# A change to a kernel

A Trainium2 kernel in raw Bass. Each change is traced through the code before it is run; then its result is given, and at the end why.

## The inputs

From the reference program:

~~~python
D_MODEL = 1024
BATCH = 1
SEQ = 128
DEPTH = 2
DEC_BATCH = 1
DEC_SEQ = 256
PAST_LEN = 128
GRID_W = 64
N_EVEN = (DEPTH + 1) // 2
N_ODD = DEPTH // 2
EPS = 1e-6
GN_EPS = 64e-5
ROPE_BASE = 10000.0
Q_BLOCK = 128
H_A = 4
DK_A = 64
DV_A = 128
ALPHA_RANK = 16
GATE_NORM = 16.0
CHUNK = 64
H_B = 8
N_B = 64
W_LORA = 64
A_LORA = 64
G_LORA = 128
H_C = 8
Q_RANK = 256
KV_RANK = 128
NOPE_C = 64
ROPE_C = 32
DV_C = 64
H_D = 4
DH_D = 64
DV_D = 128
N_EXPERTS = 16
N_GROUPS = 4
EXPERTS_PER_GROUP = N_EXPERTS // N_GROUPS
TOP_K = 2
D_FF_EXPERT = 512
MIX_WIDTH = H_A * DV_A + H_B * N_B
EVEN_SPLITS = (H_A * DK_A, H_A * DK_A, H_A * DV_A, H_A * DV_A, 2 * ALPHA_RANK,
               H_B * N_B, H_B * N_B, H_B * N_B, 2 * W_LORA, 2 * A_LORA, G_LORA)
ODD_SPLITS = (Q_RANK, KV_RANK, ROPE_C, H_D * 2 * DH_D, H_D * 2 * DH_D, H_D * DV_D)
EVEN_COLS = sum(EVEN_SPLITS)
ODD_COLS = sum(ODD_SPLITS)
kernel_name = 'hybrid_diffusion_prefix_trunk_step'
~~~

The reference program's inputs, by name, type and shape:

~~~text
x_prompt: float32 [1, 128, 1024]
x_sample: float32 [1, 256, 1024]
state_gla: float32 [1, 1, 2, 4, 64, 128]
state_rwkv: float32 [1, 1, 2, 8, 64, 64]
cache_mla_ckv: float32 [1, 1, 128, 128]
cache_mla_krope: float32 [1, 1, 128, 32]
cache_diff_k: float32 [1, 1, 4, 2, 128, 64]
cache_diff_v: float32 [1, 1, 4, 128, 128]
c: float32 [1, 1024]
c_ctx: float32 [1024]
norm_g: float32 [2, 2, 1024]
w_mod: float32 [2, 1024, 6144]
b_mod: float32 [2, 6144]
ev_w_in: float32 [1, 1024, 3488]
gla_a_up: float32 [1, 2, 16, 256]
gla_a_b: float32 [1, 2, 256]
gla_o_g: float32 [1, 128]
rw_w0: float32 [1, 2, 512]
rw_w2: float32 [1, 2, 64, 512]
rw_a0: float32 [1, 2, 512]
rw_a2: float32 [1, 2, 64, 512]
rw_g2: float32 [1, 128, 512]
rw_kk: float32 [1, 512]
rw_ka: float32 [1, 512]
rw_rk: float32 [1, 8, 64]
rw_gn_g: float32 [1, 512]
rw_gn_b: float32 [1, 512]
ev_w_out: float32 [1, 1024, 1024]
od_w_in: float32 [1, 1024, 1952]
mla_qa_g: float32 [1, 256]
mla_q_up: float32 [1, 256, 768]
mla_kva_g: float32 [1, 128]
mla_kv_up: float32 [1, 128, 1024]
mla_qn_g: float32 [1, 96]
mla_kn_g: float32 [1, 96]
diff_qn_g: float32 [1, 64]
diff_kn_g: float32 [1, 64]
diff_lam: float32 [1, 4, 64]
diff_subln_g: float32 [1, 128]
od_w_out: float32 [1, 1024, 1024]
moe_w_router: float32 [1024, 16]
moe_b_router: float32 [16]
moe_w_gate: float32 [2, 16, 1024, 512]
moe_w_up: float32 [2, 16, 1024, 512]
moe_w_down: float32 [2, 16, 512, 1024]
~~~

## The kernel

This version passes the check below. Parts that the changes do not touch are left out, as marked.

~~~python
import math
from contextlib import ExitStack
import concourse.bass as bass
from concourse import mybir
F32 = mybir.dt.float32
I32 = mybir.dt.int32
ALU = mybir.AluOpType
ACT = mybir.ActivationFunctionType
AX = mybir.AxisListType
P = 128
D = 1024
KD = D // P
TILES = 3
NTOK = TILES * P
# ... lines 15 to 17 left out
NE = 16
FF = 512
KF = FF // P
SLOTS = 3
# ... lines 22 to 42 left out
NX = (2 * NTOK - NE) // P
ROWS = (NE + NX) * P
# ... lines 45 to 62 left out
def bc(ap, axis, n):
    a = ap.unsqueeze(axis)
    shape = list(a.shape)
    shape[axis] = n
    return a.broadcast_to(shape)
def build(nc, io, known):
    seen = {}
    count = {"pe": 0, "act": 0, "dve": 0, "pool": 0}
    with ExitStack() as ctx:
# ... lines 72 to 74 left out
        def sem(name):
            if name not in sems:
                sems[name] = ctx.enter_context(nc.semaphore(name))
            return sems[name]
        for e in count:
            sem(e)
        def tick(engine, *name):
            count[engine] += 1
            if name:
                seen[name] = (engine, count[engine])
            return sem(engine), 1
        def when(*name):
            engine, value = known.get(name, ("pe", 1)) if known is not None else ("pe", 1)
            if known and name not in known:
                raise KeyError(name)
            return sem(engine), value
        def end(engine, stage):
            seen[("end", engine, stage)] = (engine, count[engine])
# ... lines 93 to 98 left out
        PB = ctx.enter_context(nc.psum_tensor("PB", [P, 8, 512], F32))
        cst = sb("cst", NCONST)
        cols = sb("cols", NCOL)
        x = sb("x", TILES * D)
        hT = sb("hT", KD * NTOK)
        ring = sb("ring", SLOTS * CHUNK)
        gate = sb("gate", 2 * 2 * D)
        modT = sb("modT", 2 * 96)
        mulA = sb("mulA", 4 * KD * 2)
        scT = sb("scT", 16)
        small = sb("small", 256)
        brout = sb("brout", 16)
        wrout = sb("wrout", KD * NE)
# ... lines 112 to 114 left out
        Xd = nc.dram_tensor("dispatched", (ROWS, D), F32, kind="Internal").ap()
        Yd = nc.dram_tensor("expert_out", (ROWS, D), F32, kind="Internal").ap()
        arena_words = 26704
        arena = sb("arena", arena_words)
        def C(name, lo=0, n=None):
            s, w = _C[name]
            return cst[:, s + lo:s + (w if n is None else lo + n)]
        xv = x[:, :].rearrange("p (t d) -> p t d", t=TILES)
        hTv = hT[:, :].rearrange("p (k n) -> p k n", k=KD)
# ... lines 124 to 129 stand in the diff
        def carve(at):
            pos = [at]
# ... lines 132 to 140 left out
        oG = take(2 * 512).rearrange("p (t n) -> p t n", t=2)
# ... lines 142 to 158 left out
        aup = take(512)
        w2 = take(512)
# ... lines 161 to 167 stand in the diff
        xn = tokm.rearrange("p (b c) n -> p b (c n)", b=2)
        take = carve(0)
# ... lines 170 to 191 left out
        xb = take(2 * D).rearrange("p (b d) -> p b d", b=2)
        xT = take(2 * D).rearrange("p (b n) -> p b n", b=2)
# ... lines 194 to 196 left out
        yb = take(2 * D).rearrange("p (b d) -> p b d", b=2)
# ... lines 198 to 200 left out
        yg = slots_x[:, 0:6 * D].rearrange("p (c d) -> p c d", c=6)
        assert 2 * D + 2 * FF == TILES * D
        htok = arena[:, 3 * CHUNK + 2 * D:3 * CHUNK + 2 * D + TILES * D].rearrange("p (t d) -> p t d", t=TILES)
# ... lines 204 to 206 left out
            a, w = _M[name]
            return cmoe[:, a:a + w]
# ... lines 209 to 220 stand in the diff
        stream += [("mix", MIX_OOUT + n, ("outp", 1, n)) for n in range(2)]
        where, landed = {}, {}
        cnt = [0] * SLOTS
        for i, (kind, src, name) in enumerate(stream):
            s = (i if i < first else i - first) % SLOTS
            cnt[s] += 1
            where[name], landed[name] = s, 16 * cnt[s]
        w_land = [sem(f"w_landed{s}") for s in range(SLOTS)]
# ... lines 229 to 240 left out
        half = NE // 2
        per = [sum(1 for n in stream[:first] if where[n[2]] == m) for m in range(SLOTS)]
        per1 = [sum(1 for n in stream[first:] if where[n[2]] == m) for m in range(SLOTS)]
        for n in stream[first:]:
            landed[n[2]] += 16 * half
# ... lines 246 to 250 left out
        for l in range(2):
            ring_base = [16 * (per[m] + l * (half + per1[m])) for m in range(SLOTS)]
            base_loop.append(loop(blk, l * NE, 2, [w_land, w_land1], [ring_base, [16 * half * l] * 3],
                                  (x_land, 16 * half * l), (y_st, 16 * half * l + 16)))
            ext = [sem(f"ext{l}_w_landed{m}") for m in range(3)]
# ... lines 256 to 261 stand in the diff
            owner = [None] * SLOTS
            def load(kind, src, name):
                s = where[name]
# ... lines 265 to 267 left out
                dram = io["w_mod"][src[0], src[1]] if kind == "mod" else io["w_mix"][src]
                sp.dma_start(ring[:, s * CHUNK:(s + 1) * CHUNK], dram).then_inc(w_land[s], 16)
# ... lines 270 to 274 left out
            def experts(l):
# ... lines 276 to 289 left out
                n_extra = nc.sync.value_load(xtab[0:1, 7:8], min_val=0, max_val=NX)
                with sp.If(n_extra > 0):
                    X = extra_loop[l]
                    sp.wait_ge(*steps_of(L, "gu", None, NE - 1))
                    sp.wait_ge(*steps_of(L, "dn", None, NE - 1))
                    with sp.Fori(0, NX) as i:
                        e = nc.sync.value_load(xtab[0:1, bass.ds(i, 1)], min_val=0, max_val=NE - 1)
                        weights(X, l, i, 0, 0, e)
                        sp.wait_ge(*steps_of(X, "xT_p", i, -1))
                        sp.dma_start(xb[:, 0, :], Xd[bass.ds(i * P + NE * P, P), :]).then_inc(X["rows"][0][0], 16)
                sp.wait_ge(*when("y_all", l))
            for item in stream[:first]:
                load(*item)
            experts(0)
            for item in stream[first:]:
# ... lines 305 to 307 left out
        def _(pool):
# ... lines 309 to 323 left out
            def late_rows(g):
                meet(pool, "pool", f"units{g}")
                dma(rowsG, io["rows_gain"].partition_broadcast(P), "ld_late")
# ... lines 327 to 335 stand in the diff
                        if v > 1:
                            pool.wait_ge(*when("t1", *w, v - 1))
# ... lines 338 to 348 stand in the diff
                for h in range(4):
                    r = 64 * (h % 2)
# ... lines 351 to 370 left out
            def experts(l):
                meet(pool, "pool", f"mixer{l}")
                dma(cmoe, io["consts_moe"], "ld_cmoe")
                pool.wait_ge(sem("xd_zero"), 32)
                pool.wait_ge(*when("rows", l))
                for t in range(TILES):
                    pool.wait_ge(*when("htok", l, t))
                    for ch in range(2):
                        pool.indirect_dma_start(
                            Xd, bass.IndirectOffsetOnAxis(ap=rows_i[:, 3 * ch + t:3 * ch + t + 1], axis=0),
# ... lines 381 to 383 left out
                with pool.Fori(0, half) as i:
                    for b in range(2):
                        pool.wait_ge(*steps_of(L, "xT_p", i, b - 2))
                        pool.dma_start(xb[:, b, :], Xd[bass.ds(i * 2 * P + b * P, P), :]).then_inc(x_land[b], 16)
                pool.wait_ge(*when("y_all", l))
                for t in range(TILES):
                    for ch in range(2):
                        pool.indirect_dma_start(
                            yg[:, 3 * ch + t, :], None, Yd,
# ... lines 393 to 420 left out
        def _(pe):
            reader = [None] * 8
            def claim(b, *name):
                if reader[b] is not None:
                    pe.wait_ge(*when(*reader[b]))
                reader[b] = name
            def mm(out, lhsT, rhs, start=True, stop=True, **k):
                return nc.tensor.matmul(out, lhsT, rhs, start=start, stop=stop, **k)
            def tp(out, in_, n=P):
                return nc.tensor.transpose(out, in_, ident[0:n, 0:n])
            def chunk_landed(*name):
                pe.wait_ge(w_land[where[name]], landed[name])
                return slot[where[name]]
            def mod_chunk(l, n, bank):
                w = chunk_landed("modp", l, n)
                claim(bank, "modT", l, n)
                for j in range(4):
                    for k in range(KD):
# ... lines 439 to 448 stand in the diff
                    claim(4 + n % 2, "gate", l, n)
                    mm(PB[:, 4 + n % 2, :], C("ones"), xn[:, 0, 512 * (n % 2):512 * (n % 2) + 512])\
# ... lines 451 to 460 left out
            def project(name, tiles, chunks, width):
                bank = 0
                for n in range(chunks):
                    w = chunk_landed(*name, n)
                    ncol = min(512, width - 512 * n)
                    for i, t in enumerate(tiles):
                        claim(bank % 4, *name, "evac", n, i)
                        for k in range(KD):
                            ins = mm(PB[:, bank % 4, 0:ncol], hTv[:, k, t * P:(t + 1) * P], w[:, k, 0:ncol],
                                     k == 0, k == KD - 1)
                        bank += 1
                        ins.then_inc(*tick("pe", *name, "p", n, i))
                    seen[(*name, n)] = ("pe", count["pe"])
# ... lines 474 to 479 left out
            def gla(g, w, combo):
                u = (g, w)
                for i, d in combo:
                    pe.wait_ge(*when("loT", g, i))
                claim(0, "ga_z", *u)
                for i, d in combo:
                    ins = mm(PB[:, 0, 256 * d:256 * d + 256], loT[0:32, i, 3, :], aup[0:32, 256 * d:256 * d + 256])
# ... lines 487 to 491 left out
                for i, d in combo:
                    inc, rest = (C("le"), C("gt")) if d == 0 else (C("ge"), C("lt"))
                    la = tmpE[0][:, 256 * d:256 * d + 256]
                    mm(PB[:, 1, 256 * d:256 * d + 256], inc, la)
                    mm(PB[:, 2, 256 * d:256 * d + 256], rest, la)
                    for j in range(2):
                        ins = mm(PB[:, 3, 4 * d + 2 * j:4 * d + 2 * j + 2], la[:, 128 * j:128 * j + 128], C("half"))
# ... lines 499 to 508 left out
                for d in range(2):
                    pe.wait_ge(*when("gqkT", *u, d))
                    for h in range(4):
                        r, j = 64 * (h % 2), h // 2
                        ins = mm(PB[:, 6 + h % 2, 256 * d + 128 * j:256 * d + 128 * j + 128],
# ... lines 514 to 516 left out
                for i, d in combo:
                    claim(d, "gout", *u, d)
                    for h in range(4):
                        mm(PB[:, d, 128 * h:128 * h + 128], G4[:, h, 128 * d:128 * d + 128],
                           E[:, i, EV + 128 * h:EV + 128 * h + 128], h == 0, False, skip_group_check=True)
                for n in range(2):
                    for i, d in combo:
# ... lines 524 to 526 left out
                        for j in range(2):
                            mm(PB[r:r + CH, d, 256 * j:256 * j + 256], TT[d][:, j, r:r + CH], SG[:, d, j, :],
                               False, n == 1, skip_group_check=True)
                        claim(2 + d, "gS", *u, d, n)
                        for j in range(2):
                            ins = mm(PB[:, 2 + d, 256 * j:256 * j + 256],
# ... lines 533 to 535 left out
            def rwkv(g, i, d):
                u = (g, i, d)
                inc, exc = (C("le"), C("lt")) if d == 0 else (C("ge"), C("gt"))
                r = 64 * d
                claim(d, "r_zw", *u)
                mm(PB[:, d, :], loT[r:r + 64, i, 0, :], w2[r:r + 64, :]).then_inc(*tick("pe", "zw", *u))
                claim(2 + d, "r_za", *u)
                mm(PB[:, 2 + d, :], loT[r:r + 64, i, 1, :], a2[r:r + 64, :]).then_inc(*tick("pe", "zr", *u))
# ... lines 544 to 546 left out
                mm(PB[:, 4, :], inc, lw)
                claim(5, "e_exc", *u)
                mm(PB[:, 5, :], exc, lw)
                claim(6, "e_wc", *u)
                for j in range(4):
                    ins = mm(PB[:, 6, 2 * j:2 * j + 2], lw[:, 128 * j:128 * j + 128], C("half"))
                ins.then_inc(*tick("pe", "rcum", *u))
# ... lines 554 to 559 stand in the diff
                    claim(p, "TT", *u, p)
                    f = (2 * hf + p) * 128
                    for a in range(4):
                        ins = tp(PB[:, p, 128 * a:128 * a + 128], tokm[:, a, f:f + 128])
                    ins.then_inc(*tick("pe", "tT", *u, p))
                for p in range(2):
                    pe.wait_ge(*when("TT", *u, p))
                    T = TT[p]
                    for b in range(2):
                        r = 64 * b
                        claim(2 + 2 * p + b, "G", *u, p)
                        for a in range(2):
                            ins = mm(PB[:, 2 + 2 * p + b, 256 * a:256 * a + 256], T[r:r + 64, 2 + a, :], T[r:r + 64, 0:2, :])
                    ins.then_inc(*tick("pe", "gram", *u, p))
                    for b in range(2):
                        r, bank = 64 * b, (6 if p == 0 else 0) + b
# ... lines 576 to 582 stand in the diff
                            pe.wait_ge(*when("XT0", *u, p))
                        else:
                            pe.wait_ge(*when("X", *u, p, v - 1))
                        pe.wait_ge(*when("LJ", *u, p, v))
                        claim(6 + p, "T1", *u, p, v)
                        for b in range(2):
                            h = 2 * p + b
                            ins = mm(PB[:, 6 + p, 128 * b:128 * b + 128], LJ4[:, h, :], X4[:, h, :])
                        ins.then_inc(*tick("pe", "t1", *u, p, v))
                    for p in range(2):
# ... lines 593 to 595 left out
                        if v < 5:
                            claim(6 + p, "X", *u, p, v)
                            for b in range(2):
                                h = 2 * p + b
                                ins = mm(PB[:, 6 + p, 256 + 128 * b:384 + 128 * b], XT4[:, h, :], T14[:, h, :])
                            ins.then_inc(*tick("pe", "dx", *u, p, v))
                        claim(p, "XT", *u, p, v)
                        for b in range(2):
# ... lines 604 to 611 stand in the diff
                        if n:
                            pe.wait_ge(*when("S", *u, p, 0))
                        claim(2 + p, "RH", *u, p, n)
                        for b in range(2):
                            h = 2 * p + b
                            V = E[:, i, EVB + (4 * hf + h) * 64:EVB + (4 * hf + h + 1) * 64]
                            mm(PB[r:r + CH, 2 + p, 64 * b:64 * b + 64], G4[:, h, 256 + r:256 + r + CH], V, b == 0, False,
                               skip_group_check=True)
                        mm(PB[r:r + CH, 2 + p, 0:128], TT[p][:, 0, r:r + CH], SR[:, d, 2 * hf + p, :], False, True,
                           skip_group_check=True).then_inc(*tick("pe", "rh", *u, p, n))
                    claim(4, "Y", *u, n)
                    for h in range(4):
                        V = E[:, i, EVB + (4 * hf + h) * 64:EVB + (4 * hf + h + 1) * 64]
                        mm(PB[r:r + CH, 4, 64 * h:64 * h + 64], G4[:, h, 384 + r:384 + r + CH], V, h == 0, False,
                           skip_group_check=True)
                    for p in range(2):
                        mm(PB[r:r + CH, 4, 128 * p:128 * p + 128], TT[p][:, 1, r:r + CH], SR[:, d, 2 * hf + p, :],
                           False, False, skip_group_check=True)
                    for p in range(2):
# ... lines 631 to 634 left out
                        for b in range(2):
                            h = 2 * p + b
                            ins = mm(PB[r:r + CH, p, 64 * b:64 * b + 64], XT4[:, h, r:r + CH], RH[:, 64 * h:64 * h + 64],
                                     skip_group_check=True)
                        ins.then_inc(*tick("pe", "uu", *u, p, n))
                    for p in range(2):
                        pe.wait_ge(*when("U", *u, p, n))
                        claim(6 + p, "S", *u, p, n)
                        f = (2 * hf + p) * 128
                        mm(PB[:, 6 + p, 0:128], tokm[r:r + CH, 2, f:f + 128], UU[r:r + CH, 128 * p:128 * p + 128],
                           True, False, skip_group_check=True)
                        mm(PB[:, 6 + p, 0:128], tokm[r:r + CH, 3, f:f + 128], E[r:r + CH, i, EVB + f:EVB + f + 128],
                           False, True, skip_group_check=True).then_inc(*tick("pe", "su", *u, p, n))
                    for h in range(4):
                        ins = mm(PB[r:r + CH, 4, 64 * h:64 * h + 64], G4[:, h, 128 + r:128 + r + CH],
# ... lines 650 to 658 left out
            def even_out(g, i, t):
                pe.wait_ge(sem("ld_late"), 32 * (g + 1))
                claim(5, "omix", g, i)
                mm(PB[:, 5, :], loT[:, i, 2, :], g2w).then_inc(*tick("pe", "gm", g, i))
                mixed_T(("omix", g, i), lambda k: (oG if k < 4 else yR)[:, i, 128 * (k % 4):128 * (k % 4) + 128], t, 0)
# ... lines 664 to 670 left out
            def router(l):
# ... lines 672 to 676 left out
                for t in range(TILES):
                    for k in range(KD):
                        ins = mm(PB[:, 0, 16 * t:16 * t + 16], hTv[:, k, t * P:(t + 1) * P],
                                 wrout[:, 16 * k:16 * k + 16], k == 0, k == KD - 1)
# ... lines 681 to 691 left out
                for t in range(TILES + 1):
                    for q in range(t):
                        ins = mm(PB[:, 1, 16 * t:16 * t + 16], M("ones"), mask[:, 16 * q:16 * q + 16], q == 0,
                                 t == TILES and q == t - 1)
                    if t < TILES:
                        mm(PB[:, 1, 16 * t:16 * t + 16], M("earlier"), mask[:, 16 * t:16 * t + 16], t == 0, True)
# ... lines 698 to 734 left out
            def experts(l):
# ... lines 736 to 755 left out
                with pe.If(n_extra > 0):
                    X = extra_loop[l]
                    for step in ("hT_v", "y_a", "y_v"):
                        pe.wait_ge(*steps_of(L, step, None, NE - 1))
# ... lines 760 to 765 left out
            def odd_keys_queries():
# ... lines 767 to 785 left out
                for kt in range(4):
                    pe.wait_ge(*when("cqT", [0, 3, 1, 2][kt]))
                    for b in range(2):
                        claim(2 + b, "k_raw", kt)
                        ins = mm(PB[:, 2 + b, :], ckT[:, kt, :], kvup[:, 512 * b:512 * b + 512])
# ... lines 791 to 810 left out
            def attend():
# ... lines 812 to 825 left out
                def scores(u):
                    q, kk, vs, n = operands(u)
                    claim(u % 2, "prob", u)
                    mm(PB[:, u % 2, 0:128 * n], q, kk).then_inc(*tick("pe", "sc", u))
# ... lines 830 to 836 left out
                def values(u):
# ... lines 838 to 841 left out
                    for k, v in enumerate(vs):
                        ins = mm(PB[:, 4 + u % 2, 0:w], probT[:, u % 2, k, :], v, k == 0, k == len(vs) - 1)
# ... lines 844 to 858 left out
            pe.wait_ge(*when("scT"))
            for n in range(EARLY_MODS):
                mod_chunk(0, n, n % 2)
            norm(0, 0)
            for g, tiles in enumerate(((0,), (1, 2))):
# ... lines 864 to 877 left out
                    lora_T(g, i)
                for w, combo in enumerate(COMBOS[g]):
# ... lines 880 to 887 stand in the diff
                for i, t in enumerate(tiles):
                    even_out(g, i, t)
                end("pe", f"out_g{g}")
            for l in range(2):
# ... lines 892 to 904 left out
                project(("outp", l), (0, 1, 2), 2, D)
# ... lines 906 to 911 left out
        def _(act):
            def step(ins, *name):
                ins.then_inc(*tick("act", *name))
                act.wait_ge(sem("act"), count["act"])
# ... lines 916 to 942 left out
            def gla(g, w):
# ... lines 944 to 948 left out
                fn(t1, t1, ACT.Ln, "ln", *u, bias=1.0)
# ... lines 950 to 957 left out
            def rwkv(g, i, d):
# ... lines 959 to 968 left out
                for hf in range(2):
                    w = (g, i, d, hf)
                    act.wait_ge(*when("tT", *w, 0))
                    if hf:
# ... lines 973 to 1000 left out
            def store(L, i, c, b, row):
# ... lines 1002 to 1006 left out
                act.dma_start(Yd[row, :], yb[:, b, :]).then_inc(L["stores"][0][b], 16)
            def experts(l):
# ... lines 1009 to 1018 left out
                for n in (NE - 2, NE - 1):
                    store(L, None, n, n % 2, slice(n * P, (n + 1) * P))
                n_extra = nc.scalar.value_load(xtab[0:1, 7:8], min_val=0, max_val=NX)
                with act.If(n_extra > 0):
                    X = extra_loop[l]
                    for b in range(2):
                        act.wait_ge(*loads_of(L, y_st[b], L["stores"][1], None, NE - 2 + b))
                    with act.Fori(0, NX) as i:
                        rows_copy(X, i, 0, 0)
                        silu(X, i, 0, 0)
                        store(X, i, 0, 0, bass.ds(i * P + NE * P, P))
                    act.wait_ge(*loads_of(X, X["stores"][0][0], X["stores"][1], None, NX - 1))
                for b in range(2):
                    act.wait_ge(*loads_of(L, y_st[b], L["stores"][1], None, NE - 2 + b))
                fn(small[:, 254:255], small[:, 75:76], ACT.Copy, "y_all", l)
# ... lines 1034 to 1046 stand in the diff
                    fn(E[:, i, EGL:EGL + 128], E[:, i, EGL:EGL + 128], ACT.Sigmoid, "lora", g, i)
                    root("kk", g, i)
                for w, combo in enumerate(COMBOS[g]):
                    gla(g, w)
                    for i, d in combo:
# ... lines 1052 to 1056 left out
            for l in range(2):
# ... lines 1058 to 1089 left out
                for t in range(TILES):
# ... lines 1091 to 1094 left out
                    seen[("htok", l, t)] = ("act", count["act"])
# ... lines 1096 to 1099 left out
        def _(dve):
            V = nc.vector
            def step(ins, *name):
                ins.then_inc(*tick("dve", *name))
                dve.wait_ge(sem("dve"), count["dve"])
# ... lines 1105 to 1113 left out
            def red(out, a, *name, op=ALU.add):
                step(V.tensor_reduce(out, a, AX.X, op), *name)
            def rstd(n, scale, eps, *name):
                ts(small[:, 0:n], small[:, 0:n], scale, eps, ALU.mult, ALU.add, "var", *name)
# ... lines 1118 to 1120 left out
            def mod_chunk(l, n, bank):
                dve.wait_ge(*when("modp", l, n))
                tt(modTv[:, l, 4 * n:4 * n + 4, :], PB[:, bank, 0:8].rearrange("p (j c) -> p j c", c=2),
                   bc(cols[:, COL_BM + 48 * l + 4 * n:COL_BM + 48 * l + 4 * n + 4], 2, 2), ALU.add, "modT", l, n)
                for s in range(2):
                    if n == 6 * s + 3:
# ... lines 1127 to 1137 stand in the diff
                        dve.wait_ge(*when("spread", l, n - 2))
                    col = modTv[:, l, 24 * s + 16 + 4 * h:24 * s + 20 + 4 * h, c]
                    tt(xn[:, 0, 512 * h:512 * h + 512].rearrange("p (j n) -> p j n", j=4), bc(ident, 1, 4), bc(col, 2, P),
# ... lines 1141 to 1144 left out
            def gate_copy(l, n):
                s, c, h = n // 4, n // 2 % 2, n % 2
                dve.wait_ge(*when("spread", l, n))
                cp(gatev[:, c, s, 512 * h:512 * h + 512], PB[:, 4 + n % 2, :], "gate", l, n)
            def norm(l, s):
                cp(small[:, 72:73], small[:, 70:71], "norm_in", l, s)
                dve.wait_ge(*when("sq", l, s, TILES - 1))
                r = rstd(TILES, 1.0 / D, EPS, "norm", l, s)
# ... lines 1153 to 1156 left out
                for t in range(TILES):
                    cond = 0 if t == 0 else 1
                    dve.wait_ge(*when("xnT", l, s, t, 0))
                    for k in range(4):
                        ts(hTv[:, k, t * P:(t + 1) * P], PB[:, 6, 128 * k:128 * k + 128],
                           mulAv[:, l, s, k, cond:cond + 1], modTv[:, l, 24 * s + k, cond:cond + 1],
                           ALU.mult, ALU.add, *(("hT", l, s, t, 0) if k == 3 else ()))
# ... lines 1164 to 1174 left out
            def prepare(g, i):
# ... lines 1176 to 1185 left out
                tt(h8(kk), h8(kk), bc(r, 2, 64), ALU.mult)
# ... lines 1187 to 1189 left out
            def gla(g, w, combo, done):
# ... lines 1191 to 1193 left out
                tt(la, PB[:, 0, :], R(rowsE, "gla_a_b"), ALU.add, "ga_z", *u)
                dve.wait_ge(*when("ln", *u))
                stt(la, la, 0.0, t1, ALU.min, ALU.subtract, "la", *u)
                dve.wait_ge(*when("g_exp", *u))
                for i, d in combo:
# ... lines 1199 to 1206 left out
                for d in range(2):
                    m = C("le") if d == 0 else C("ge")
                    for b in range(2):
                        tt(G4[:, b:4:2, 128 * d:128 * d + 128],
                           PB[:, 6 + b, 256 * d:256 * d + 256].rearrange("p (j n) -> p j n", j=2), bc(m, 1, 2),
                           ALU.mult, *(("gatt", *u) if b and d else ()))
                for n in range(2):
                    for i, d in combo:
                        c = n if d == 0 else 1 - n
                        dve.wait_ge(*when("gu", *u, d, n))
                        tt(tmpE[1].rearrange("p (j n) -> p j n", j=2), PB[:, 2 + d, :].rearrange("p (j n) -> p j n", j=2),
                           bc(C("bdg"), 1, 2), ALU.mult)
                        for j in range(2):
                            q = 16 + 4 * d + 2 * j + c
                            stt(SG[:, d, j, :], SG[:, d, j, :], small[:, q:q + 1],
                                tmpE[1][:, 256 * j:256 * j + 256], ALU.mult, ALU.add, *(("gS", *u, d, n) if j else ()))
                for i, d in combo:
                    if i not in done:
                        cp(oG[:, i, :], PB[:, d, :], "gout", *u, d)
                        done.add(i)
                    else:
                        tt(oG[:, i, :], oG[:, i, :], PB[:, d, :], ALU.add, "gout", *u, d)
            def rwkv(g, i, d, first):
# ... lines 1230 to 1232 left out
                tt(tmpE[0], PB[:, d, :], R(rowsE, "rw_w0", 512 * d, 512), ALU.add, "r_zw", *u)
                dve.wait_ge(*when("zr", *u))
                tt(tmpE[1], PB[:, 2 + d, :], R(rowsE, "rw_a0", 512 * d, 512), ALU.add, "r_za", *u)
# ... lines 1236 to 1240 left out
                stt(tokm[:, 3, :], tmpE[1], -1.0, R(rowsE, "rw_ka"), ALU.add, ALU.mult)
                stt(tokm[:, 3, :], tokm[:, 3, :], 1.0, kb, ALU.add, ALU.mult)
                tt(tokm[:, 3, :], tokm[:, 3, :], tmpE[2], ALU.mult, "tokm", *u)
                lvl, lvl_t = (C("lvl0"), C("lvl1")) if d == 0 else (C("lvl1"), C("lvl0"))
                strict = cst[:, _C["lt" if d == 0 else "gt"][0]:_C["lt" if d == 0 else "gt"][0] + 256]
                for hf in range(2):
                    w = (g, i, d, hf)
                    dve.wait_ge(*when("tT", *w, 1))
                    cp(TB.rearrange("p a n -> p (a n)"), PB[:, 1, :], "TT", *w, 1)
                    for p in range(2):
                        h = slice(2 * p, 2 * p + 2)
                        dve.wait_ge(*when("gram", *w, p))
                        tt(G4[:, h, :].rearrange("p h (a n) -> p (h a) n", a=2),
                           PB[:, 2 + 2 * p:4 + 2 * p, :].rearrange("p h (a n) -> p (h a) n", a=2),
                           bc(strict, 1, 4), ALU.mult, "G", *w, p)
                        dve.wait_ge(*when("gramL", *w, p))
                        b0 = 6 if p == 0 else 0
                        tt(T14[:, h, :], PB[:, b0:b0 + 2, 0:128], bc(lvl_t[:, 0:128], 1, 2), ALU.mult, "X0", *w, p)
# ... lines 1259 to 1265 stand in the diff
                            if v < 5:
                                dve.wait_ge(*when("dx", *w, p, v))
                                tt(X4[:, h, :], X4[:, h, :], PB[:, 6 + p, 256:512].rearrange("p (h n) -> p h n", h=2),
                                   ALU.subtract, "X", *w, p, v)
# ... lines 1270 to 1277 stand in the diff
                        for p in range(2):
                            dve.wait_ge(*when("rh", *w, p, n))
                            ts(RH[r:r + CH, 128 * p:128 * p + 128], PB[r:r + CH, 2 + p, 0:128], -1.0, None, ALU.mult, None,
                               "RH", *w, p, n)
                        for p in range(2):
                            j = 2 * hf + p
                            dve.wait_ge(*when("su", *w, p, n))
                            tmp = SG_tmp[:, 128 * p:128 * p + 128]
                            tt(tmp, SR[:, d, j, :], PB[:, 6 + p, 0:128], ALU.add)
                            stt(SR[:, d, j, :], tmp, small[:, 32 + 2 * j + c:33 + 2 * j + c], C("bdr"), ALU.mult, ALU.mult,
                                "S", *w, p, n)
                        dve.wait_ge(*when("yy", *w, n))
                        yo = yR[r:r + CH, i, 256 * hf:256 * hf + 256]
                        if first:
# ... lines 1292 to 1297 stand in the diff
                tt(tmp, o, o, ALU.mult)
                red(small[:, 0:4], h8(tmp, 4))
                r = rstd(4, 1.0 / 128, EPS, "og", g, i)
                tt(h8(o, 4), h8(o, 4), bc(r, 2, 128), ALU.mult)
                tt(h8(o, 4), h8(o, 4), bc(R(rowsG, "gla_o_g"), 1, 4), ALU.mult)
# ... lines 1303 to 1306 left out
                tt(h8(y), h8(y), bc(small[:, 8:16], 2, 64), ALU.subtract)
# ... lines 1308 to 1310 left out
                tt(h8(y), h8(y), bc(r, 2, 64), ALU.mult)
                tt(y, y, R(rowsG, "rw_gn_g"), ALU.mult)
                tt(y, y, R(rowsG, "rw_gn_b"), ALU.add)
                tt(h8(tmp), h8(E[:, i, EVB:EVB + 512]), bc(bon[:, i, :], 2, 64), ALU.mult)
                tt(y, y, tmp, ALU.add)
# ... lines 1316 to 1322 left out
            def residual(l):
                bank = 0
                for n in range(2):
                    for t in range(TILES):
# ... lines 1327 to 1331 left out
                        tt(xs, xs, tmp, ALU.add)
                        bank += 1
            def route(l):
# ... lines 1335 to 1346 left out
                tie = bc(C("tie").rearrange("p (e j) -> p e j", e=4), 1, 12)
                dve.wait_ge(sem("ld_router"), 32)
                dve.wait_ge(*when("scores", l))
                tt(v16(sel), v16(s), bc(brout[:, :], 1, TILES), ALU.add)
                tt(v44(c1), bc(v4(sel), 2, 4), bc(v4(sel), 3, 4), ALU.is_gt)
                tt(v44(c2), bc(v4(sel), 2, 4), bc(v4(sel), 3, 4), ALU.is_equal)
                tt(v44(c2), v44(c2), tie, ALU.mult)
                tt(c1, c1, c2, ALU.add)
# ... lines 1355 to 1358 left out
                tt(v44(c1[:, 0:48]), bc(v4(gsc), 2, 4), bc(v4(gsc), 3, 4), ALU.is_gt)
                tt(v44(c2[:, 0:48]), bc(v4(gsc), 2, 4), bc(v4(gsc), 3, 4), ALU.is_equal)
                tt(v44(c2[:, 0:48]), v44(c2[:, 0:48]), tie[:, 0:TILES], ALU.mult)
                tt(c1[:, 0:48], c1[:, 0:48], c2[:, 0:48], ALU.add)
                red(grank[:, 0:12], c1[:, 0:48].rearrange("p (g j) -> p g j", j=4))
                ts(grank[:, 0:12], grank[:, 0:12], 0.5, None, ALU.is_lt, None)
                tt(v4(mask), v4(mask), bc(grank[:, 0:12], 2, 4), ALU.mult, "mask", l)
# ... lines 1366 to 1368 left out
                tt(v16(gw), v16(gw), bc(rec[:, 0:TILES], 2, 16), ALU.mult)
                dve.wait_ge(sem("ld_cmoe"), 16 * (l + 1))
                tri = M("tri16").rearrange("p (e j) -> p e j", e=16)
                tt(big.rearrange("p (t e j) -> p t e j", t=TILES, e=16), bc(v16(mask), 2, 16), bc(tri, 1, TILES), ALU.mult)
# ... lines 1373 to 1380 left out
                tt(xbk, xbk, ov, ALU.add)
                tt(big[:, 0:256].rearrange("p (e j) -> p e j", e=16), bc(xbk, 1, 16), tri, ALU.mult)
                red(off, big[:, 0:256].rearrange("p (e j) -> p e j", e=16))
                tt(cum, off, xbk, ALU.add)
                ts(ov, off, float(CAP), float((NE - 1) * P), ALU.mult, ALU.add)
# ... lines 1386 to 1420 left out
            def experts(l):
# ... lines 1422 to 1437 left out
                with dve.If(n_extra > 0):
                    X = extra_loop[l]
                    for b in range(2):
                        dve.wait_ge(*loads_of(L, y_st[b], L["stores"][1], None, NE - 2 + b))
# ... lines 1442 to 1471 left out
            def odd_prepare():
# ... lines 1473 to 1509 left out
                for kt in range(4):
# ... lines 1511 to 1517 left out
                    cp(hv[:, :, 64:96], bc(kr, 1, 8))
# ... lines 1519 to 1545 left out
            def attend():
# ... lines 1547 to 1558 left out
                def out(u):
# ... lines 1560 to 1569 left out
                    else:
                        tt(rec, rec, small[:, 62:63], ALU.mult)
                        stt(o, PB[:, 4 + u % 2, 0:128], rec, o, ALU.mult, ALU.add, "ov", u)
# ... lines 1573 to 1588 left out
            step(V.memset(zeros, 0.0), "zeros")
# ... lines 1590 to 1594 left out
            for n in range(EARLY_MODS):
                mod_chunk(0, n, n % 2)
            norm(0, 0)
# ... lines 1598 to 1604 stand in the diff
                    step(V.memset(RH, 0.0))
                    step(V.memset(UU, 0.0))
                else:
# ... lines 1608 to 1621 left out
                done, done_y = set(), set()
                for w, combo in enumerate(COMBOS[g]):
                    gla(g, w, combo, done)
# ... lines 1625 to 1632 stand in the diff
                        dve.wait_ge(*when("state_out_p", d))
                        cp(stg[:, d, :], PB[:, d, :], "state_out", d)
# ... lines 1635 to 1656 left out
def constants():
# ... lines 1658 to 1660 left out
    c = np.zeros((P, NCONST), np.float32)
# ... lines 1662 to 1678 left out
    put("one", 1.0)
    m = np.zeros((P, NMOE), np.float32)
    for name, v in (("earlier", a < b), ("ones", 1.0), ("row0", np.arange(NE) * P), ("extra", np.arange(80) // 16),
# ... lines 1682 to 1696 left out
def layout(i):
    import numpy as np
    def blocks(w):
        n = -(-w.shape[1] // 512) * 512
        w = np.concatenate([w, np.zeros((w.shape[0], n - w.shape[1]), w.dtype)], 1) if n != w.shape[1] else w
        return w.reshape(KD, P, n // 512, 512).transpose(2, 1, 0, 3).reshape(n // 512, P, CHUNK)
# ... lines 1703 to 1706 left out
    a["x"] = np.concatenate([i["x_prompt"].reshape(1, P, D), i["x_sample"].reshape(2, P, D)], 0)
# ... lines 1708 to 1711 left out
    for l in range(2):
        for m, n in enumerate(("moe_w_gate", "moe_w_up")):
            a[f"w_moe{l}{m}"] = i[n][l].reshape(NE, KD, P, FF).transpose(0, 2, 1, 3).reshape(NE, P, CHUNK)
        a[f"w_moe{l}2"] = i["moe_w_down"][l].reshape(NE, KF, P, D).transpose(0, 2, 1, 3).reshape(NE, P, CHUNK)
# ... lines 1716 to 1721 left out
    a["w_router"] = i["moe_w_router"].reshape(KD, P, NE).transpose(1, 0, 2).reshape(P, KD * NE)
# ... lines 1723 to 1755 left out
~~~

## The check

Each version is built for the chip and then run in the instruction-level simulator with its race detector on. The run must end, and the outputs must be finite and agree with the reference within bounds. A version can fail by a data race, a semaphore race, a deadlock, NaN or inf, wrong values, a read of memory that it has not written, or a refusal by the build. The simulator fills memory that was never written with NaN and refuses most reads of bytes that still belong to an earlier tile.

## Change 1, to the kernel above

~~~diff
--- before.py
+++ after.py
@@ -124,6 +124,9 @@
         slot = [ring[:, s * CHUNK:(s + 1) * CHUNK].rearrange("p (k n) -> p k n", k=KD) for s in range(SLOTS)]
         slot_dn = [ring[:, s * CHUNK:(s + 1) * CHUNK].rearrange("p (k n) -> p k n", k=KF) for s in range(SLOTS)]
         gatev = gate[:, :].rearrange("p (c s d) -> p c s d", c=2, s=2)
+        msum = gate[:, 0:2 * D].rearrange("p (b c n) -> p b c n", b=2, c=2)
+        mprod = gate[:, 2 * D:3 * D].rearrange("p (c n) -> p c n", c=2)
+        zeros = gate[:, 3 * D:4 * D]
         modTv = modT[:, :].rearrange("p (l j c) -> p l j c", l=2, c=2)
         mulAv = mulA[:, :].rearrange("p (l s k c) -> p l s k c", l=2, s=2, c=2)
         ident = C("ident")
@@ -161,7 +164,6 @@
         a2 = take(512)
         rowsG = tokm.rearrange("p a n -> p (a n)")[:, 0:NROW_G]
         g2w = tokm[:, 3, :]
-        zeros = oG.rearrange("p t n -> p (t n)")
         TT = (TA, TB)
         tmpE = X4.rearrange("p h n -> p (h n)"), XT4.rearrange("p h n -> p (h n)"), T14.rearrange("p h n -> p (h n)")
         stg = G4
@@ -209,12 +211,14 @@
         def R(rows, name, lo=0, n=None):
             s, w = _R[name]
             return rows[:, s + lo:s + (w if n is None else lo + n)]
-        EARLY_MODS = 4
-        mods_in = [[(0, n) for n in range(EARLY_MODS, 12)], [(1, n) for n in range(12)]]
+        EARLY_MODS, PIECES, LEVELS = 4, 14, 5
+        later = [(0, n) for n in range(EARLY_MODS, 12)] + [(1, n) for n in range(12)]
+        in_group0 = 4 * PIECES // KD
+        mods_in = [later[:in_group0], later[in_group0:]]
         stream = [("mod", (0, n), ("modp", 0, n)) for n in range(EARLY_MODS)]
         for g in range(2):
             stream += [("mix", MIX_EIN + n, ("ein", g, n)) for n in range(7)]
-            stream += [("mod", ln, ("modp", *ln)) for ln in mods_in[g]]
+            stream += [("mod", ln, ("msum", *ln)) for ln in mods_in[g]]
         stream += [("mix", MIX_EOUT + n, ("outp", 0, n)) for n in range(2)]
         first = len(stream)
         stream += [("mix", MIX_OIN + n, ("oin", n)) for n in range(4)]
@@ -256,6 +260,11 @@
             extra_loop.append(loop(steps(f"ext{l}"), 0, 1, [ext], [[0] * 3],
                                    ([sem(f"ext{l}_x_landed")], 0), ([sem(f"ext{l}_y_stored")], 16)))
         COMBOS = [[((0, 0), (0, 1))], [((0, 0), (1, 1)), ((1, 0), (0, 1))]]
+        def summed_before(g, i, d, hf):
+            h = 4 * g + 2 * [u for combo in COMBOS[g] for u in combo].index((i, d)) + hf
+            return later[PIECES * max(h - 1, 0) // KD:PIECES * h // KD]
+        def summed_last(g):
+            return later[PIECES * 3 // KD:in_group0] if g == 0 else later[PIECES * 11 // KD:]
         block = ctx.enter_context(nc.Block())
         @block.sync
         def _(sp):
@@ -327,9 +336,30 @@
                 dma(g2w, io["rw_g2"], "ld_late")
             nc.gpsimd.memset(SG, 0.0).then_inc(*tick("pool", "SG0"))
             nc.gpsimd.memset(SR, 0.0).then_inc(*tick("pool", "SR0"))
-            def level_blocks(g, i, d, hf):
+            def mod_piece(e):
+                if e >= KD * len(later):
+                    return
+                m, k = e // KD, e % KD
+                w = slot[where[("msum", *later[m])]]
+                if k == 0:
+                    pool.wait_ge(w_land[where[("msum", *later[m])]], landed[("msum", *later[m])])
+                    if m > 1:
+                        pool.wait_ge(*when("modp", *later[m - 2]))
+                acc = msum[:, m % 2, :, :]
+                out = mprod if k else acc
+                if summed:
+                    pool.wait_ge(sem("pool"), summed[-1])
+                nc.gpsimd.tensor_tensor(out, bc(w[:, k, :], 1, 2), bc(scT[:, 2 * k:2 * k + 2], 2, 512), ALU.mult)                    .then_inc(*tick("pool"))
+                if k:
+                    pool.wait_ge(sem("pool"), count["pool"])
+                    nc.gpsimd.tensor_tensor(acc, acc, mprod, ALU.add)                        .then_inc(*tick("pool", *(("msum", *later[m]) if k == KD - 1 else ())))
+                summed.append(count["pool"])
+            summed = []
+            def level_blocks(g, i, d, hf, e):
                 lvl = C("lvl0") if d == 0 else C("lvl1")
                 for v in range(1, 6):
+                    if v > 1:
+                        mod_piece(e + v - 2)
                     for p in range(2):
                         w = (g, i, d, hf, p)
                         pool.wait_ge(*when("G", *w))
@@ -338,11 +368,16 @@
                         nc.gpsimd.tensor_tensor(LJ4[:, 2 * p:2 * p + 2, :], G4[:, 2 * p:2 * p + 2, 0:128],
                                                 bc(lvl[:, 128 * v:128 * v + 128], 1, 2), ALU.mult)\
                             .then_inc(*tick("pool", "LJ", *w, v))
+                for k in range(LEVELS - 1, PIECES):
+                    mod_piece(e + k)
             def units(g):
+                e = PIECES * 4 * g
                 for combo in COMBOS[g]:
                     for i, d in combo:
                         for hf in range(2):
-                            level_blocks(g, i, d, hf)
+                            level_blocks(g, i, d, hf, e)
+                            e += PIECES
+            pool.wait_ge(*when("scT"))
             units(0)
             late_rows(0)
             for d in range(2):
@@ -439,10 +474,14 @@
                         ins = mm(PB[:, bank, 2 * j:2 * j + 2], w[:, k, 128 * j:128 * j + 128], scT[:, 2 * k:2 * k + 2],
                                  k == 0, k == KD - 1)
                 ins.then_inc(*tick("pe", "modp", l, n))
-            fill = [list(m) for m in mods_in]
-            def filler(g):
-                if fill[g]:
-                    mod_chunk(*fill[g].pop(0), 5)
+            def mod_columns(l, n):
+                pe.wait_ge(*when("msum", l, n))
+                claim(5, "modT", l, n)
+                for j in range(4):
+                    for c in range(2):
+                        ins = mm(PB[:, 5, 2 * j + c:2 * j + c + 1], msum[:, later.index((l, n)) % 2, c, 128 * j:128 * j + 128],
+                                 C("one"))
+                ins.then_inc(*tick("pe", "modp", l, n))
             def spread_gates(l):
                 for n in range(8):
                     pe.wait_ge(*when("diag", l, n))
@@ -554,6 +593,8 @@
                 pe.wait_ge(*when("tokm", *u))
                 for hf in range(2):
                     rwkv_half(g, i, d, hf)
+                    for ln in summed_before(g, i, d, hf):
+                        mod_columns(*ln)
             def rwkv_half(g, i, d, hf):
                 u = (g, i, d, hf)
                 for p in range(2):
@@ -576,7 +617,6 @@
                         claim(bank, "X0", *u, p)
                         ins = mm(PB[:, bank, 0:128], T[r:r + 64, 0, :], T[r:r + 64, 2, :])
                     ins.then_inc(*tick("pe", "gramL", *u, p))
-                filler(g)
                 for v in range(1, 6):
                     for p in range(2):
                         if v == 1:
@@ -604,8 +644,6 @@
                             h = 2 * p + b
                             ins = mm(PB[:, p, 128 * b:128 * b + 128], T14[:, h, :], XT4[:, h, :])
                         ins.then_inc(*tick("pe", "dxt", *u, p, v))
-                    if v == 3:
-                        filler(g)
                 for n, c in enumerate((0, 1) if d == 0 else (1, 0)):
                     r = CH * c
                     for p in range(2):
@@ -880,8 +918,8 @@
                     gla(g, w, combo)
                     for i, d in combo:
                         rwkv(g, i, d)
-                while fill[g]:
-                    filler(g)
+                for ln in summed_last(g):
+                    mod_columns(*ln)
                 end("pe", f"units{g}")
                 if g == 0:
                     states_T("state_out", lambda d, j: SR[:, d, j, :], ("S", 0, 0, 1, 1, 1, 1))
@@ -1034,13 +1072,14 @@
             act.wait_ge(sem("ld_const"), 32)
             fn(scT[:, :], cols[:, COL_C:COL_C + 16], ACT.Silu, "scT")
             norm(0, 0)
-            act.wait_ge(*when("zeros"))
-            act.dma_start(Xd.rearrange("(b p) d -> p b d", p=P), bc(zeros, 1, NE + NX)).then_inc(sem("xd_zero"), 16)
-            act.dma_start(Yd[NE * P:ROWS, :].rearrange("(b p) d -> p b d", p=P), bc(zeros, 1, NX)).then_inc(sem("xd_zero"), 16)
             for g, tiles in enumerate(((0,), (1, 2))):
                 if g:
                     meet(act, "act", "out_g0")
                 copies(("ein", g), tiles, 7, EVEN, E)
+                if g == 0:
+                    act.wait_ge(*when("zeros"))
+                    act.dma_start(Xd.rearrange("(b p) d -> p b d", p=P), bc(zeros, 1, NE + NX)).then_inc(sem("xd_zero"), 16)
+                    act.dma_start(Yd[NE * P:ROWS, :].rearrange("(b p) d -> p b d", p=P), bc(zeros, 1, NX)).then_inc(sem("xd_zero"), 16)
                 for i in range(len(tiles)):
                     act.wait_ge(*when("e_ready", g, i))
                     fn(E[:, i, EWL:EWL + 128], E[:, i, EWL:EWL + 128], ACT.Tanh)
@@ -1127,11 +1166,9 @@
                         ng = bc(cols[:, COL_NG + 8 * (2 * l + s):COL_NG + 8 * (2 * l + s) + 8], 2, 2)
                         stt(mulAv[:, l, s, :, :], modTv[:, l, 24 * s + 8:24 * s + 16, :], 1.0, ng, ALU.add, ALU.mult,
                             "mulA", l, s)
-            fill = [list(m) for m in mods_in]
-            def filler(g):
-                if fill[g]:
-                    mod_chunk(*fill[g].pop(0), 5)
             def spread_gates(l):
+                if l == 0:
+                    dve.wait_ge(sem("xd_zero"), 32)
                 for n in range(8):
                     s, c, h = n // 4, n // 2 % 2, n % 2
                     if n > 1:
@@ -1259,7 +1296,6 @@
                         tt(X4[:, h, :], bc(ident, 1, 2), T14[:, h, :], ALU.subtract)
                         tt(T14[:, h, :], G4[:, h, 0:128], bc(lvl[:, 0:128], 1, 2), ALU.mult)
                         tt(XT4[:, h, :], bc(ident, 1, 2), T14[:, h, :], ALU.subtract, "XT0", *w, p)
-                    filler(g)
                     for v in range(1, 6):
                         for p in range(2):
                             h = slice(2 * p, 2 * p + 2)
@@ -1270,8 +1306,6 @@
                             dve.wait_ge(*when("dxt", *w, p, v))
                             tt(XT4[:, h, :], XT4[:, h, :], PB[:, p, 0:256].rearrange("p (h n) -> p h n", h=2),
                                ALU.subtract, "XT", *w, p, v)
-                        if v == 4:
-                            filler(g)
                     for n in range(2):
                         c = (n, 1 - n)[d]
                         r = CH * c
@@ -1292,6 +1326,8 @@
                             cp(yo, PB[r:r + CH, 4, 0:256], "Y", *w, n)
                         else:
                             tt(yo, yo, PB[r:r + CH, 4, 0:256], ALU.add, "Y", *w, n)
+                    for ln in summed_before(g, i, d, hf):
+                        mod_chunk(*ln, 5)
             def even_out(g, i):
                 dve.wait_ge(sem("ld_late"), 32 * (g + 1))
                 o, y, tmp = oG[:, i, :], yR[:, i, :], tmpE[0]
@@ -1598,7 +1634,6 @@
             for g, tiles in enumerate(((0,), (1, 2))):
                 copies(("ein", g), tiles, 7, EVEN, E)
                 if g == 0:
-                    dve.wait_ge(sem("xd_zero"), 32)
                     dve.wait_ge(sem("ld_even"), 16 * 5)
                     dve.wait_ge(*when("SG0"))
                     dve.wait_ge(*when("SR0"))
@@ -1625,8 +1660,8 @@
                     for i, d in combo:
                         rwkv(g, i, d, i not in done_y)
                         done_y.add(i)
-                while fill[g]:
-                    filler(g)
+                for ln in summed_last(g):
+                    mod_chunk(*ln, 5)
                 end("dve", f"units{g}")
                 if g == 0:
                     for d in range(2):
~~~

### Trace

1. Hunks in order.
 - Views: `msum` = gate[0:2D], `mprod` = gate[2D:3D], `zeros` = gate[3D:4D]. The old `zeros` view over `oG` goes.
 - Constants `EARLY_MODS, PIECES, LEVELS = 4, 14, 5`, the list `later`, and `in_group0`. Stream names of the 20 later chunks become ("msum", l, n).
 - `summed_before` and `summed_last` choose which chunks PE and DVE finish, and where.
 - Pool: `mod_piece`, called inside and after `level_blocks`; a wait on "scT" before `units(0)`.
 - PE: `filler` goes; `mod_columns` (bank 5, "msum", "modp") runs after each `rwkv_half` and after the units of a group.
 - ACT: the zero DMAs move behind the first `copies`.
 - DVE: `filler` goes; `mod_chunk(*ln, 5)` runs after each half and after the units. The `xd_zero` wait moves into `spread_gates(0)`.

2. Shapes and legality. `gate` holds 4·1024 words. msum is 2·2·512 = 2048, mprod is 2·512 = 1024 and zeros is 1024, so the three fill it exactly without overlap. In `mod_piece`, `bc(w[:, k, :], 1, 2)` is [128, 2, 512] and `bc(scT[:, 2k:2k+2], 2, 512)` is [128, 2, 512], equal to the output. All operands are in SBUF; the Trainium skill says GpSimd cannot touch PSUM, and none of these do. `put("one", 1.0)` exists, and the matmul writes 128 partitions by one column of bank 5. The shapes close.

3. Arithmetic. For k = 0 the product goes to `acc`, and for k > 0 to `mprod`, followed by an add after a wait on `count["pool"]`. PE then sums over partitions with a ones column. This is sum over k and p of w·scT, the same quantity `mod_chunk` computes. Within Pool, `summed[-1]` orders each piece after the previous one. `scT` is covered by the new wait. No fault in values.

4. Is `zeros` stored to DRAM before the gate is overwritten? `spread_gates(0)` has `dve.wait_ge(sem("xd_zero"), 32)`, and two DMAs of 16 each give 32. The writes of msum and mprod lie in other columns. Closed by that wait.

5. Piece counts in `level_blocks`. For v = 2..5 the call is `mod_piece(e + v - 2)`, giving e..e+3; the tail loop runs k = 4..13. That is 14 pieces per half. In units(0), e = 0, 14, 28, 42 for the four halves; in units(1) it starts at 56. A chunk m takes pieces 8m..8m+7.

6. Which chunks does PE finish after which half? For h = 0 the slice is later[0:0]; h = 1 gives later[0 : 14//8 = 1]; h = 2 gives later[1:3]; h = 3 gives later[3:5]. In `rwkv`, the call follows the half: `rwkv_half(g, i, d, hf)` and then `for ln in summed_before(...): mod_columns(*ln)`. So "modp" for later[0] is signalled only after all of `rwkv_half` of h = 1 has been issued.

7. When does Pool need that signal? Two msum buffers alternate by `m % 2`, and for k == 0 with m > 1 the code has `pool.wait_ge(*when("modp", *later[m - 2]))`. Chunk m = 2 starts at piece 16. In h = 0 the pieces are 0..13 (m = 0 and part of m = 1), with no such wait. In h = 1, e = 14:
 - v = 1: no piece, LJ for v = 1.
 - v = 2: piece 14, m = 1, k = 6.
 - v = 3: piece 15, m = 1, k = 7, signals "msum" of later[1].
 - v = 4: piece 16, m = 2, k = 0: waits for "modp" of later[0].
 This call stands before the loop `for p in range(2)` that writes LJ for v = 4.

8. Can PE reach the "modp" tick without LJ v = 4 of h = 1? In `rwkv_half`, each v has `pe.wait_ge(*when("LJ", *u, p, v))`. PE stops at v = 4, p = 0. The tick for later[0] comes from `mod_columns` after that half. The early mods tick ("modp", 0, 0..3), which are other names, since later[0] is (0, 4). Pool therefore waits on PE's later tick, and PE waits on Pool's LJ at v = 4. Both wait in program order, and no other printed place ticks ("modp", 0, 4). The cycle holds on every schedule.

9. Is the value of the wait perhaps smaller than needed? `when` returns `known[name]`, the PE count recorded by `tick` for that name. Ticks for `t1` at v = 4 of the same half come earlier in that count, so the required count cannot be met while PE sits at v = 4. Suspicion confirmed.

10. The group edge. For g = 1 the first unit (0, 0) has index 0, so hf = 0 gives h = 4 and `summed_before` returns later[42//8 = 5 : 56//8 = 7]. `summed_last(0)` is also later[5:7]. Those two chunks are finished twice, and the second `tick` overwrites `seen` for "modp" and "modT". The first DVE `mod_chunk(later[5])` in group 0 would then wait for PE's tick in group 1, while the second `mod_columns` of `summed_last(0)` claims bank 5 and waits for the overwritten "modT". This is a second cycle, later in the run.

11. Remaining places. The bank 5 claims name "modT", the DVE reader, so an ordinary claim keeps PE and DVE apart. The owner wait in `load` is left out, so its names cannot be followed. The call sites of `spread_gates` are left out too; by DVE program order the last printed mod work is in `summed_last(1)`.

12. Forecast. Nothing found earlier than the second half of the first unit is faulty. There the cycle of steps 7 and 8 is met first: Pool before LJ v = 4 waits for a PE result that PE issues only after using LJ v = 4. It is certain, ahead of the duplicate of step 10, which is of the same kind. The run should hang.

Verdict before the run: it deadlocks (chance of passing: 2 in 100).

### Result

The version deadlocked.

~~~text
DeadlockException: Deadlock detected!
simulate(): machine quiescent with 7 timeline(s) still parked — deadlock:
  Core 0: PE waits for PL, PL waits for PE.
  The program has branches, so an instruction said to be still to come may never run.
  Core 0: PE is stuck at I-2285 (EventSemaphore, just before kernel.py:463): pool (Sem103) is 49 and must be >= 51. PL I-488 (TensorTensor, kernel.py:352) would add 1, but comes 1 instruction after I-487, where PL is stuck; 376 more instructions would add to it.
  Core 0: PL is stuck at I-487 (EventSemaphore, just before kernel.py:352): pe (Sem100) is 102 and must be >= 127. PE I-2287 (Matmult, kernel.py:463) would add 1, but comes 2 instructions after I-2285, where PE is stuck; 843 more instructions would add to it.
  Core 0: ACT is stuck at I-7421 (Activation, kernel.py:955): pe (Sem100) is 102 and must be >= 103. PE I-2287 (Matmult, kernel.py:463) would add 1, but comes 2 instructions after I-2285, where PE is stuck; 843 more instructions would add to it.
  Core 0: DVE is stuck at I-9267 (TensorTensor, kernel.py:1145): pe (Sem100) is 102 and must be >= 105. PE I-2287 (Matmult, kernel.py:463) would add 1, but comes 2 instructions after I-2285, where PE is stuck; 843 more instructions would add to it.
  Core 0: SP is stuck at I-82 (DMACopy, kernel.py:278): pool (Sem103) is 49 and must be >= 68. PL I-488 (TensorTensor, kernel.py:352) would add 1, but comes 1 instruction after I-487, where PL is stuck; 376 more instructions would add to it.
~~~

## Trying a fix

Steps 7 and 8 found it: PE, at 102, needs `pool` 51 for "LJ" at v = 4 of h = 1; Pool, at 49, needs `pe` 127, `modp` of later[0]. Finishing sums before each half supplies it. Step 10's duplicate needs a lower bound of 4 * g.

~~~diff
--- before.py
+++ after.py
@@ -263,5 +263,5 @@
         def summed_before(g, i, d, hf):
             h = 4 * g + 2 * [u for combo in COMBOS[g] for u in combo].index((i, d)) + hf
-            return later[PIECES * max(h - 1, 0) // KD:PIECES * h // KD]
+            return later[PIECES * max(h - 1, 4 * g) // KD:PIECES * h // KD]
         def summed_last(g):
             return later[PIECES * 3 // KD:in_group0] if g == 0 else later[PIECES * 11 // KD:]
@@ -593,7 +593,7 @@
                 pe.wait_ge(*when("tokm", *u))
                 for hf in range(2):
-                    rwkv_half(g, i, d, hf)
                     for ln in summed_before(g, i, d, hf):
                         mod_columns(*ln)
+                    rwkv_half(g, i, d, hf)
             def rwkv_half(g, i, d, hf):
                 u = (g, i, d, hf)
@@ -1283,4 +1283,6 @@
                 for hf in range(2):
                     w = (g, i, d, hf)
+                    for ln in summed_before(g, i, d, hf):
+                        mod_chunk(*ln, 5)
                     dve.wait_ge(*when("tT", *w, 1))
                     cp(TB.rearrange("p a n -> p (a n)"), PB[:, 1, :], "TT", *w, 1)
@@ -1327,6 +1329,4 @@
                         else:
                             tt(yo, yo, PB[r:r + CH, 4, 0:256], ALU.add, "Y", *w, n)
-                    for ln in summed_before(g, i, d, hf):
-                        mod_chunk(*ln, 5)
             def even_out(g, i):
                 dve.wait_ge(sem("ld_late"), 32 * (g + 1))
~~~

Pieces 0 to 3 of a half can start chunk m only if m - 2 ended nine pieces earlier, in an earlier half, so PE has finished it before this half. A start in the tail holds back no LJ. The slices now cover 0 to 6 and 7 to 19 once each, and DVE follows PE's order on bank 5. The risk left is the unprinted place of `spread_gates(0)`, which overwrites msum; it likely follows both groups. Chance of passing: 86 in 100.

The patched version passed the check.

The run confirms that the sums finished before each half end the cycle; the patched version was not run on a chip. The patch cures the fault. The bound `4 * g` was not tested alone. "A start in the tail holds back no LJ" is false: Pool's next half stands behind it; PE gives that release before it needs those LJ. Given up is part of the overlap of Pool's tail with PE's next `rwkv_half`: PE now waits, before a half, for the chunks whose last piece falls in the half before, while Pool's later pieces can still run beside it. The guess at `spread_gates(0)` rests on left-out lines.

## Why change 1 failed

Two in-order engines must not each wait for a tick that the other issues only after its own wait. The rule comes from the code. Before the change Pool's `level_blocks` issued only LJ, behind "G" and `t1` of v - 1, and `filler` let PE read the ring slots without any sum from Pool. The Trainium skill's page "Debugging Trainium Hangs" names unsatisfiable waits as a cause of hangs, so a chip would hang too.

The trace in hindsight. The forecast was right. Steps 6 to 8 decided it. Step 1 is loose where it has `mod_piece` called after `level_blocks`, since the tail loop stands inside that function, as step 5 counts it. Step 10's second cycle was never reached by the failing run. The patched version does not have it, since the bound `4 * g` leaves nothing for the first half of group 1. Step 11 left the owner wait in `load` open; it rested on left-out lines, and the message shows only that SP was parked behind the same Pool progress.

To carry over. When side work is interleaved into an engine's stream with a rotating buffer, find every trip that waits for a buffer's release, beginning with the first, and check that the releasing engine does not first need something the waiting engine issues after that wait.
